# A change to a kernel

A Trainium2 kernel in raw Bass. Each change is traced through the code before it is run; then its result is given, and at the end why.

## The inputs

From the reference program:

~~~python
D_MODEL = 1024
BATCH = 1
SEQ = 1024
DEPTH = 1
DEC_BATCH = 8
DEC_SEQ = 1
PAST_LEN = 256
PAGE_SIZE = 128
N_HEADS = 8
HEAD_DIM = 64
ATT_WIDTH = N_HEADS * HEAD_DIM
IDX_HEADS = 4
IDX_DIM = 64
TOPK_MAX = 256
Q_BLOCK = 128
N_BUCKETS = 32
MAX_DISTANCE = 128
SSM_WIDTH = 512
GROUP = 16
N_GROUPS = SSM_WIDTH // GROUP
STATE_DIM = 64
DT_MIN = 0.001
DT_MAX = 0.1
D_FF = 4 * D_MODEL
CONV_W = 3
EPS = 1e-6
SPLITS = (ATT_WIDTH, ATT_WIDTH, ATT_WIDTH, IDX_HEADS * IDX_DIM, IDX_DIM, IDX_HEADS, SSM_WIDTH, D_MODEL, D_MODEL)
IN_WIDTH = sum(SPLITS)
kernel_name = "dsa_s5_gated_hybrid_step"
~~~

The reference program's inputs, by name, type and shape:

~~~text
x_prompt: float32 [1, 1024, 1024]
x_sample: float32 [8, 1, 1024]
cache_k: float32 [1, 20, 128, 8, 64]
cache_v: float32 [1, 20, 128, 8, 64]
cache_kidx: float32 [1, 20, 128, 64]
state_ssm_re: float32 [1, 8, 32, 64]
state_ssm_im: float32 [1, 8, 32, 64]
state_conv: float32 [1, 8, 2, 8192]
page_table: int32 [8, 2]
rel_bias: float32 [32, 8]
w_in: float32 [1, 1024, 4420]
g_pre_mix: float32 [1, 1024]
g_post_mix: float32 [1, 1024]
lam_re: float32 [1, 32, 64]
lam_im: float32 [1, 32, 64]
log_dt: float32 [1, 32]
b_re: float32 [1, 32, 64, 16]
b_im: float32 [1, 32, 64, 16]
c_re: float32 [1, 32, 16, 64]
c_im: float32 [1, 32, 16, 64]
d_skip: float32 [1, 512]
w_glu: float32 [1, 512, 512]
b_glu: float32 [1, 512]
w_att_out: float32 [1, 512, 1024]
w_ssm_out: float32 [1, 512, 1024]
w_o: float32 [1, 1024, 1024]
g_pre_ffn: float32 [1, 1024]
g_post_ffn: float32 [1, 1024]
w_up: float32 [1, 1024, 8192]
conv_w: float32 [1, 3, 8192]
conv_b: float32 [1, 8192]
w_down: float32 [1, 4096, 1024]
~~~

## The kernel

This version passes the check below. Parts that the changes do not touch are left out, as marked.

~~~python
from collections import namedtuple
from contextlib import ExitStack
import itertools
import math
import numpy as np
import concourse.bass as bass
from concourse import mybir
ALU = mybir.AluOpType
ACT = mybir.ActivationFunctionType
AX = mybir.AxisListType
F32 = mybir.dt.float32
F32R = mybir.dt.float32r
I32 = mybir.dt.int32
P = 128
# ... lines 15 to 17 left out
NS = 8
# ... lines 19 to 25 left out
JH, ID = 4, 64
TOPK = 256
PAST, PAGE = 256, 128
SK = PAST + 1
STOPK = SK // 4
# ... lines 31 to 45 left out
def project(pe, ps, slot, wh, wl, xh, xl, kt, m=P, first=True, last=True, cs=range(3)):
# ... lines 47 to 52 left out
def thirds(ps, slot, m=P):
# ... lines 54 to 72 left out
class SsmParameters:
# ... lines 74 to 99 left out
    def load_small(self, sp, g):
        for q, src in enumerate((g.lam_re, g.lam_im)):
            for half in range(2):
                sp.dma_start(self.lam_st[:, q, half, :], src).then_inc(self.par_in, 16)
# ... lines 104 to 108 left out
    def load_large(self, sp, g):
# ... lines 110 to 112 left out
        for q, (lo_, hi_) in enumerate(((g.c_re, g.c_im), (g.c_im, g.c_re))):
            for half, src in enumerate((lo_, hi_)):
                sp.dma_start(self.c_st[:, q, :, half * ST:(half + 1) * ST],
# ... lines 116 to 121 left out
        ps = g.ps
# ... lines 123 to 128 left out
        ps = g.ps
# ... lines 130 to 136 left out
        ps, steps = g.ps, [0]
        def step(ins):
            ins.then_inc(self.steps, 1)
            steps[0] += 1
            dve.wait_ge(self.steps, steps[0])
# ... lines 142 to 211 left out
        for dst, bank in ((self.c_x, 3), (self.c_s, 2)):
# ... lines 213 to 242 left out
def phase_mix(nc, g):
    GB, NBATCH = 4, NG // 4
    US0 = 32
    with ExitStack() as ctx:
        sb = lambda n, s, d=F32: ctx.enter_context(nc.sbuf_tensor("j_" + n, s, d))
        ps, par = g.ps, g.par
# ... lines 249 to 368 left out
        def _(sp):
# ... lines 370 to 427 left out
            for v in range(NU):
# ... lines 429 to 449 left out
                if v == 1:
                    par.load_large(sp, g)
                    for q, parts in enumerate(((g.state_re, g.state_im), (g.state_im, g.state_re))):
                        for half, src in enumerate(parts):
                            rows = src.rearrange("s g p -> (s g) p").rearrange("(t r) p -> r t p", r=P)
                            sp.dma_start(st[:, :, q, half * ST:(half + 1) * ST], rows).then_inc(st_in, 16)
# ... lines 456 to 469 left out
                if v == UK:
                    sp.wait_ge(last_copied, 1)
                    for half, (pd, sd) in enumerate(((g.ssm_re_prompt, g.ssm_re_sample), (g.ssm_im_prompt, g.ssm_im_sample))):
                        cs = slice(half * ST, (half + 1) * ST)
# ... lines 474 to 477 left out
                    sp.dma_start(g.kidx_prompt.rearrange("(i p) c -> p i c", p=P),
                                 kw_tok[:, 0:NT, 0:ID]).then_inc(kw_out, 16)
                    sp.dma_start(g.kidx_sample, kw_tok[0:NS, NT, 0:ID]).then_inc(kw_out, 16)
# ... lines 481 to 493 left out
            def step(ins):
                ins.then_inc(pool_step, 1)
                steps[0] += 1
                pool.wait_ge(pool_step, steps[0])
# ... lines 498 to 568 left out
        def _(act):
# ... lines 570 to 602 left out
            def evacuate(v, c):
# ... lines 604 to 607 left out
                if kind == "kw":
                    act.activation(g.kiT2[ID:P, cs], ps[0:ID, t % 2, 0:CH], ACT.Copy)
                if kind in ("u", "v") and c == 0:
# ... lines 611 to 613 left out
                    elif kind == "v":
# ... lines 615 to 768 left out
        def _(dve):
            steps = [0]
            def step(ins):
                ins.then_inc(dve_step, 1)
                steps[0] += 1
                dve.wait_ge(dve_step, steps[0])
# ... lines 775 to 791 left out
            def search(n):
                for _ in range(n):
# ... lines 794 to 798 left out
                    elif b >= 0:
# ... lines 800 to 820 left out
            def accumulate(s):
# ... lines 822 to 824 left out
                for e in range(2):
                    w = kw_tok[:, i, ID + h0 + e:ID + h0 + e + 1]
# ... lines 827 to 932 left out
        def _(pe):
# ... lines 934 to 999 left out
            def score(s):
# ... lines 1001 to 1005 left out
                pe.matmul(ps[:, 6, 0:n], g.qiT[0:ID, h0 // 2, i * P:(i + 1) * P], g.kwT[0:ID, c:c + n],
                          start=True, stop=True)
                pe.matmul(ps[:, 7, 0:n], g.qiT[ID:P, h0 // 2, i * P:(i + 1) * P], g.kiT2[ID:P, c:c + n],
# ... lines 1009 to 1094 left out
            def y_products(b):
                s = b % 2
                pe.wait_ge(x_ready, b + 1)
                pe.wait_ge(mi_in, 16 * L * (b + 1))
                if b == 0:
                    pe.wait_ge(st_copied, 1)
                for q in range(GB):
                    o = ps[:, 3, q * P:(q + 1) * P]
                    pe.matmul(o, u[:, q, 0:P], mi[:, q, :], start=True, stop=False)
                    pe.matmul(o, xall[:, q, 0:NC], cl[:, s, q, 1:L + 1, :].rearrange("p l c -> p (l c)"),
                              start=False, stop=True)
                for q in range(GB):
                    o = ps[0:NS, 5, q * GC:(q + 1) * GC]
                    pe.matmul(o, u[:, q, P:P + NS], mi[:, q, P - GC:P], start=True, stop=False)
                    mm = pe.matmul(o, x0[:, :, b * GB + q], cl[:, s, q, 1, :], start=False, stop=True)
                mm.then_inc(y_done, 1)
            def y_turn(b):
                pe.wait_ge(y_gelu, b + 1)
                if b:
                    pe.wait_ge(y_copied, b)
                else:
                    pe.wait_ge(tok_copied, 4)
                for l in range(L):
                    pe.transpose(psf[0:GB * GC, 6 * BANK + l * P:6 * BANK + (l + 1) * P], y[:, l, :], g.ident[:, :])
                pe.transpose(ps[0:GB * GC, 3, 0:NS], ys, g.ident[0:NS, 0:NS]).then_inc(y_turned, 1)
            def q_turn():
                pe.wait_ge(evac, 3 * UK)
                pe.wait_ge(x_ready, NBATCH)
                for m in range(4):
                    mm = pe.transpose(ps[0:NS, 2, m * P:(m + 1) * P], g.qT[:, m, NP:T], g.ident[:, :])
                mm.then_inc(q_turned, 1)
            def last_turn():
                pe.wait_ge(x1_ready, 1)
                pe.transpose(ps[0:NG, 4, 0:P], x_last, g.ident[:, :])
                for t in range(2):
                    mm = pe.transpose(ps[:, 5, t * P:(t + 1) * P],
                                      x1[:, 4 * t:4 * t + 4, :].rearrange("p s g -> p (s g)"), g.ident[:, :])
                mm.then_inc(last_turned, 1)
            pe.wait_ge(ident_in, 16)
            for i in range(3):
                x_turn(i)
            for v, c in thirds_of:
                third(v, c)
            turn(len(turned_units) - 1)
DIST = 383
def bucket_of_distance():
    exact = NB // 2
    def bucket(n):
        return n if n < exact else min(NB - 1, exact + int(math.log(n / exact) / math.log(128 / exact) * (NB - exact)))
    return [bucket(max(n, 0)) for n in range(1024)]
def phase_attention(nc, g, mix_sems):
    with ExitStack() as ctx:
        sb = lambda n, s, d=F32: ctx.enter_context(nc.sbuf_tensor("t_" + n, s, d))
        ps, sem = g.ps, lambda n: g.sem("t_" + n)
        psf = ps[:, :, :].rearrange("p b c -> p (b c)")
        NLG = 4
        NPAIR = NT * H // 2
        TB, TRING, YB = 4, 3, 7
        vv = sb("v", [P, NT, AW])
        mask01 = sb("mask01", [P, P + 2 * P])
        mb = sb("mb", [P, 2, NP])
        lg = sb("lg", [P, NLG, NP])
        pt = sb("pt", [P, 2, 2, NP])
        rq = sb("rq", [P, 2, 2, HD])
        rb = sb("rb", [P, 2, P])
        yn = sb("yn", [P, 2, P])
        qm, wcol, wtmp, m8 = (sb("qm", [P, NS // 2, NS * JH]), sb("wcol", [NS * JH, 1]), sb("wtmp", [NS * JH, NS]),
                              sb("m8", [NS, 8]))
        kx_st = sb("kx", [P, 2, NS, ID])
        sc32, sel = kx_st[0:NS * JH, :, :, :].rearrange("p q b c -> p (q b c)")[:, 0:SK], g.sel
        mx, nmx, den, rden = (sb(n, [P, NT * H]) for n in ("mx", "nmx", "den", "rden"))
        v0_in, v_in, m_ready, mb_done = (sem(n) for n in ("v0_in", "v_in", "m_ready", "mb_done"))
        s_done, l_done, nmx_done, e_done, r_done, rq_done, turned, y_done, yn_done, yh_done, yl_done = (
            sem(n) for n in ("s_done", "l_done", "nmx_done", "e_done", "r_done", "rq_done", "turned", "y_done",
                             "yn_done", "yh_done", "yl_done"))
        pt_done = [sem(f"pt_done{e}") for e in range(2)]
        tab_in, kx_in, next_in, kept = (sem(n) for n in ("tab_in", "kx_in", "next_in", "kept"))
        qm_ready, ix_turned, ix_copied, ix_w, ix_read, ix_done, ix_ready, ix_summed, ix_taken, ix_step = (
            sem("ix_" + n) for n in ("qm_ready", "turned", "copied", "w", "read", "done", "ready", "summed",
                                     "taken", "step"))
        const_in = sem("const_in")
        nc.clear_and_free_semaphores(mix_sems)
        block = ctx.enter_context(nc.Block())
        IX = 9
        ROUNDS = STOPK // 8
        masks = [mask01[:, 0:P], mask01[:, P:3 * P]] + list(g.mask)
        SPREAD = 2
        halves = [k for n in range(NPAIR)
                  for k in [(n, e, f) for f in range(1 + (n // 4 >= 4)) for e in range(2)] + [(n, 0, SPREAD)]]
        turn_no = {k: t for t, k in enumerate(halves)}
# ... lines 1185 to 1191 stand in the diff
            return sum(1 for k in halves[:turn_no[n, e, f] + 1] if copier(*k) == copier(n, e, f))
        def half(n, e, f):
            js = blocks(n, f)
            return pt[:, n % 2, e, js[0] * P:(js[-1] + 1) * P], ps[:, bank(turn_no[n, e, f]), 0:len(js) * P]
        def blocks(n, f):
            i = n // 4
            return range(4 * f, min(i + 1, 4 * f + 4))
        def bank(t):
            return TB + t % TRING
        @block.sync
        def _(sp):
            v_tok = g.v_prompt.rearrange("(i p) c -> p i c", p=P)
            sp.dma_start(g.table[:, :], g.page_table.rearrange("b n -> (b n)").unsqueeze(0)).then_inc(tab_in, 16)
            sp.dma_start(vv[:, 0:1, :], v_tok[:, 0:1, :]).then_inc(v0_in, 16)
            for dst, src in ((g.jsel[ID:ID + JH, :], g.c_jsel), (g.ownT32[:, :], g.c_own32)):
                sp.dma_start(dst, src).then_inc(const_in, 16)
            sp.wait_ge(tab_in, 16)
            for b in range(NS):
                if b == 2:
                    sp.dma_start(vv[:, 1:NT, :], v_tok[:, 1:NT, :]).then_inc(v_in, 16)
                for q in range(2):
                    page = sp.value_load(g.table[0:1, 2 * b + q:2 * b + q + 1], min_val=0, max_val=g.cache_k.shape[0] - 1)
                    sp.dma_start(kx_st[:, q, b, :], g.cache_kidx[bass.ds(page, 1), :, :].rearrange(
                        "a p c -> p (a c)")).then_inc(kx_in, 16)
            for n, (dst, src) in enumerate((
                    (g.own[:, :], g.c_own), (g.ownT64[0:NS * H, :], g.c_own64),
                    (g.ownT64[NS * H:P, :], g.c_own64), (g.hsel[0:NS * H, :], g.c_headsel), (g.hsel[NS * H:P, :], g.c_headsel),
                    (g.rel_s[:, :], g.rel_bias), (g.onehot_s[:, :], g.c_onehot_s),
                    (g.gT[:, :, :], g.d_g), (g.w_glu_st[:, :, :], g.w_glu.rearrange("(k p) n -> p k n", p=P)))):
                sp.dma_start(dst, src).then_inc(next_in, 16)
            sp.dma_start(g.b_l[:, :], g.b_glu.rearrange("(m p) -> p m", p=P), allow_slow_non_contiguous=True).then_inc(next_in, 16)
            sp.wait_ge(kx_in, 16 * 2 * NS)
            sp.wait_ge(next_in, 16 * 10)
        @block.gpsimd
        def _(pool):
            def mask_bias(n, e):
                i, m = divmod(n, 4)
                w, near = (i + 1) * P, min(2 * P, (i + 1) * P)
                if n:
                    pool.wait_ge(l_done, 2 * n + e - 1)
                if m == 0 and w > near:
                    pool.tensor_copy(mb[:, e, 0:w - near], masks[i][:, 0:w - near])
                pool.tensor_tensor(mb[:, e, w - near:w], masks[i][:, w - near:w], g.t8[:, 2 * m + e, 2 * P - near:],
                                   ALU.add).then_inc(mb_done, 1)
            pool.wait_ge(m_ready, 1)
            mask_bias(0, 0)
            mask_bias(0, 1)
            pool.memset(qm[:, :, :], 0.0).then_inc(kept, 1)
            pool.tensor_copy(g.sqi[:, :, :], g.qiT[:, :, NP:T]).then_inc(kept, 1)
            pool.tensor_copy(g.skw[:, :], g.kwT[:, NP:T]).then_inc(kept, 1)
            for n in range(NPAIR):
                if n + 1 < NPAIR:
                    mask_bias(n + 1, 0)
                    mask_bias(n + 1, 1)
                pool.wait_ge(r_done, 2 * n + 2)
                if n >= 2:
                    pool.wait_ge(turned, turn_no[n - 2, 0, SPREAD] + 1)
                pool.tensor_copy(rq[:, n % 2, :, :], over(rden[:, 2 * n:2 * n + 2], HD)).then_inc(rq_done, 1)
        @block.scalar
        def _(act):
            def probs(n, e):
                k, w = 2 * n + e, (n // 4 + 1) * P
                act.wait_ge(nmx_done, k + 1)
                act.activation(lg[:, k % NLG, 0:w], lg[:, k % NLG, 0:w], ACT.Exp,
                               bias=nmx[:, k:k + 1], accum_out=den[:, k:k + 1]).then_inc(e_done, 1)
            def pt_copy(n, e, f):
                dst, src = half(n, e, f)
                act.wait_ge(turned, turn_no[n, e, f] + 1)
                if n >= 2:
                    act.wait_ge(y_done, n - 1)
                act.activation(dst, src, ACT.Copy).then_inc(pt_done[0], 1)
            def r_copy(n):
                act.wait_ge(turned, turn_no[n, 0, SPREAD] + 1)
                if n >= 2:
                    act.wait_ge(yn_done, n - 1)
                act.activation(rb[:, n % 2, :], r_cols(n), ACT.Copy).then_inc(pt_done[0], 1)
            def y_high(n):
                i, m = divmod(n, 4)
                act.wait_ge(yn_done, n + 1)
                act.activation(g.ya_h[:, m, i * P:(i + 1) * P], yn[:, n % 2, :], ACT.Copy).then_inc(yh_done, 1)
            def index_keys(half):
                act.wait_ge(ix_turned, 2)
                act.activation(g.kxT[:, 2 * half:2 * half + 2, 0:PAST], ps[:, 1 + 2 * half, :].rearrange("p (b k) -> p b k", b=2),
                               ACT.Copy).then_inc(ix_copied, 1)
            for n in range(NPAIR + 4):
                if n == IX + 1:
                    index_keys(0)
                    index_keys(1)
                if n < NPAIR:
                    probs(n, 0)
                if 1 <= n < NPAIR + 1:
                    pt_copy(n - 1, 0, 0)
                if n < NPAIR:
                    probs(n, 1)
                if 1 <= n < NPAIR + 1 and (n - 1) // 4 >= 4:
                    pt_copy(n - 1, 0, 1)
                    pt_copy(n - 1, 1, 1)
                if 1 <= n < NPAIR + 1:
                    r_copy(n - 1)
                if 3 <= n < NPAIR + 3:
                    y_high(n - 3)
        @block.vector
        def _(dve):
            dve.memset(mask01[:, P:2 * P], 0.0)
            dve.tensor_scalar(mask01[:, 0:P], g.nci[:, :], HIDE, None, ALU.mult)
            dve.tensor_scalar(mask01[:, 2 * P:3 * P], g.nci[:, :], HIDE, None, ALU.mult).then_inc(m_ready, 1)
            def logits(n, e):
                k, w = 2 * n + e, (n // 4 + 1) * P
                dve.wait_ge(s_done, k + 1)
                dve.wait_ge(mb_done, k + 1)
                if n >= 2:
                    dve.wait_ge(turned, turn_no[n - 2, e, 1 if (n - 2) // 4 >= 4 else 0] + 1)
                dve.tensor_tensor_reduce(out=lg[:, k % NLG, 0:w], in0=psf[:, e * 1024:e * 1024 + w],
                                         in1=mb[:, e, 0:w], scale=0.125, scalar=-3.0e38, op0=ALU.add, op1=ALU.max,
                                         accum_out=mx[:, k:k + 1]).then_inc(l_done, 1)
                dve.wait_ge(l_done, k + 1)
                dve.tensor_scalar(nmx[:, k:k + 1], mx[:, k:k + 1], -1.0, None, ALU.mult).then_inc(nmx_done, 1)
            def recip(n, e):
                k = 2 * n + e
                dve.wait_ge(e_done, k + 1)
                dve.reciprocal(rden[:, k:k + 1], den[:, k:k + 1]).then_inc(r_done, 1)
            def pt_copy(n):
                dst, src = half(n, 1, 0)
                dve.wait_ge(turned, turn_no[n, 1, 0] + 1)
                if n >= 2:
                    dve.wait_ge(y_done, n - 1)
                dve.tensor_copy(dst, src).then_inc(pt_done[1], 1)
            def y_norm(n):
                dve.wait_ge(y_done, n + 1)
                if n >= 2:
                    dve.wait_ge(yh_done, n - 1)
                    dve.wait_ge(yl_done, n - 1)
                dve.wait_ge(pt_done[0], copies(n, 0, SPREAD))
                dve.tensor_tensor(yn[:, n % 2, :], y_cols(n), rb[:, n % 2, :], ALU.mult).then_inc(yn_done, 1)
            def y_low(n):
                i, m = divmod(n, 4)
                dve.wait_ge(yh_done, n + 1)
                o = g.ya_h[:, m, i * P:(i + 1) * P]
                dve.tensor_tensor(g.ya_l[:, m, i * P:(i + 1) * P], yn[:, n % 2, :], o.bitcast(F32),
                                  ALU.subtract).then_inc(yl_done, 1)
            def spread_queries(e, j):
                r0, h0 = (j % 2) * ID, e * ID
                dst = qm[h0:h0 + ID, :, :].rearrange("p m n -> p (m n)")
                o = e * JH + j
                dve.tensor_copy(dst[:, o:o + (NS * JH + 2 * JH) * (NS // 2 - 1) + 1:NS * JH + 2 * JH],
                                g.sqi[r0:r0 + ID, j // 2, e::2]).then_inc(qm_ready, 1)
            def own_key(e):
                dve.tensor_copy(g.kxT[e * ID:(e + 1) * ID, :, PAST:SK], g.skw[0:ID, e::2].unsqueeze(2)).then_inc(qm_ready, 1)
            steps = [0]
            def step(ins):
                ins.then_inc(ix_step, 1)
                steps[0] += 1
                dve.wait_ge(ix_step, steps[0])
            def index_weights():
                dve.wait_ge(ix_w, 1)
                step(dve.tensor_tensor(wtmp[:, :], ps[0:NS * JH, 3, 0:NS], g.ownT32[:, :], ALU.mult))
                dve.tensor_reduce(wcol[:, :], wtmp[:, :], AX.X, ALU.add).then_inc(ix_read, 1)
                dve.wait_ge(ix_read, 1)
                dve.wait_ge(ix_done, 1)
                dve.tensor_scalar(sc32, ps[0:NS * JH, 1, 0:SK], 0.0, wcol[:, 0:1], ALU.max, ALU.mult).then_inc(ix_ready, 1)
            def index_sum():
                dve.wait_ge(ix_summed, 1)
                dve.tensor_copy(sel[:, :], ps[0:NS, 3, 0:SK]).then_inc(ix_taken, 1)
                dve.wait_ge(ix_taken, 1)
            def take_largest():
                step(dve.max(m8[:, :], sel[:, :]))
                step(dve.match_replace(out=sel[:, :], in_to_replace=m8[:, :], in_values=sel[:, :], imm_value=TAKEN))
            for n in range(NPAIR + 4):
                if n < NPAIR:
                    logits(n, 0)
                    logits(n, 1)
                if 1 <= n < NPAIR + 1:
                    pt_copy(n - 1)
                if n < NPAIR:
                    recip(n, 0)
                    recip(n, 1)
                if n >= 4:
                    y_low(n - 4)
                if 2 <= n < NPAIR + 2:
                    y_norm(n - 2)
                if n == 0:
                    dve.wait_ge(kept, 3)
                if n < 2 * JH:
                    spread_queries(*divmod(n, JH))
                elif n < 2 * JH + 2:
                    own_key(n - 2 * JH)
                elif n == IX + 3:
                    index_weights()
                elif n == IX + 5:
                    index_sum()
                elif IX + 6 <= n < IX + 6 + ROUNDS:
                    take_largest()
                elif n == IX + 6 + ROUNDS:
                    dve.tensor_scalar(sel[:, :], sel[:, :], -3.2e38, HIDE, ALU.is_gt, ALU.mult)
        @block.tensor
        def _(pe):
            def scores(n):
                i, m = divmod(n, 4)
                w = (i + 1) * P
                if n:
                    pe.wait_ge(l_done, 2 * n)
                for c in range(0, w, BANK):
                    nc_ = min(BANK, w - c)
                    for e in range(2):
                        r = e * HD
                        mm = pe.matmul(psf[:, e * 1024 + c:e * 1024 + c + nc_], g.qT[r:r + HD, m, i * P:(i + 1) * P],
                                       g.kT[r:r + HD, m, c:c + nc_], start=True, stop=True)
                        if c + nc_ == w:
                            mm.then_inc(s_done, 1)
            def ring_free(t):
                if t >= TRING:
                    was = halves[t - TRING]
                    pe.wait_ge(pt_done[copier(*was)], copies(*was))
            def turn(n):
                for f in range(1 + (n // 4 >= 4)):
                    for e in range(2):
                        k, t = 2 * n + e, turn_no[n, e, f]
                        if f == 0:
                            pe.wait_ge(e_done, k + 1)
                        ring_free(t)
                        for q, j in enumerate(blocks(n, f)):
                            mm = pe.transpose(ps[:, bank(t), q * P:(q + 1) * P], lg[:, k % NLG, j * P:(j + 1) * P],
                                              g.ident[:, :])
                        mm.then_inc(turned, 1)
            def spread(n):
                pe.wait_ge(rq_done, n + 1)
                ring_free(turn_no[n, 0, SPREAD])
                pe.matmul(r_cols(n), rq[:, n % 2, :, :].rearrange("p e d -> p (e d)"), g.ident[:, :],
                          start=True, stop=True).then_inc(turned, 1)
            def weigh(n):
                i, m = divmod(n, 4)
                for f in range(1 + (i >= 4)):
                    for e in range(2):
                        pe.wait_ge(pt_done[copier(n, e, f)], copies(n, e, f))
                if n == 0:
# ... lines 1427 to 1434 stand in the diff
                        mm = pe.matmul(y_cols(n)[r:r + HD, :], vv[:, j, h * HD:(h + 1) * HD],
                                       pt[:, n % 2, e, j * P:(j + 1) * P], start=(j == 0), stop=(j == i),
                                       skip_group_check=True)
                mm.then_inc(y_done, 1)
            def index_turn(half):
                if half == 0:
                    pe.wait_ge(kx_in, 16 * 2 * NS)
                for m in range(2):
                    for q in range(2):
                        b = 4 * half + 2 * m
                        mm = pe.transpose(ps[:, 1 + 2 * half, (2 * m + q) * P:(2 * m + q + 1) * P],
                                          kx_st[:, q, b:b + 2, :].rearrange("p b c -> p (b c)"), g.ident[:, :])
                mm.then_inc(ix_turned, 1)
            def index_scores():
                pe.wait_ge(ix_copied, 2)
                pe.wait_ge(const_in, 16 * 2)
                pe.wait_ge(qm_ready, 2 * JH + 2)
                pe.matmul(ps[0:NS * JH, 3, 0:NS], g.jsel[ID:ID + JH, :], g.skw[ID:ID + JH, :], start=True, stop=True).then_inc(ix_w, 1)
                for m in range(NS // 2):
                    mm = pe.matmul(ps[0:NS * JH, 1, 0:SK], qm[:, m, :], g.kxT[:, m, :], start=(m == 0), stop=(m == NS // 2 - 1))
                mm.then_inc(ix_done, 1)
            def index_sum():
                pe.wait_ge(ix_ready, 1)
                pe.matmul(ps[0:NS, 3, 0:SK], g.ownT32[:, :], sc32, start=True, stop=True).then_inc(ix_summed, 1)
            for n in range(NPAIR + 2):
                if n == 4 * NT // 2:
                    pe.wait_ge(ix_taken, 1)
                if n < NPAIR:
                    scores(n)
                if n >= 2:
                    weigh(n - 2)
                if 1 <= n < NPAIR + 1:
                    turn(n - 1)
                    spread(n - 1)
                if n == IX:
                    index_turn(0)
                    index_turn(1)
                elif n == IX + 2:
                    index_scores()
                elif n == IX + 4:
                    index_sum()
def phase_late(nc, g):
    BH = NS * H
    NTH = 3 * 4
    with ExitStack() as ctx:
        sb = lambda n, s, d=F32: ctx.enter_context(nc.sbuf_tensor("a_" + n, s, d))
        ps, sem = g.ps, lambda n: g.sem("a_" + n)
        gT, wst = g.gT, g.w_glu_st
        wh, wl = sb("wh", [P, 4, SW], F32R), sb("wl", [P, 4, SW], F32R)
        with ExitStack() as after_gate:
            late_v = after_gate.enter_context(nc.sbuf_tensor("a_late_v", [P, 4, 2, AW], F32))
        xh, xl = sb("xh", [P, 4, T], F32R), sb("xl", [P, 4, T], F32R)
        sg = sb("sg", [P, 2, T])
        kk, prod = sb("k", [P, 2, 2, AW]), sb("prod", [P, 2, AW])
        first_v = sb("v", [P, 4, 2, AW])
        qs, ks, vs = (sb(n, [NS, AW]) for n in ("qs", "ks", "vs"))
        pick, q_h, q_l = sb("pick", [NS, NS, P], F32R), sb("q_h", [NS, AW], F32R), sb("q_l", [NS, AW], F32R)
        one, gs0 = sb("one", [BH, 1]), sb("gs0", [P, T])
        lgT = sb("lgT", [P, 2, BH])
        self8, self64, selfc = sb("self8", [NS, H]), sb("self64", [BH, H]), sb("selfc", [BH, 1])
        lg, dmsk = sb("lg", [BH, SK]), sb("dmsk", [BH, SK])
        rel_rep = lg[0:NB, 0:NS * H].rearrange("p (b h) -> p b h", h=H)
        mx, nmx, den, rden = (sb(n, [BH, 1]) for n in ("mx", "nmx", "den", "rden"))
        pself = sb("pself", [BH, NS])
        DIAG = BH + H
        pT = sb("pT", [P, NS * BH + NS * DIAG])
        psT = sb("psT", [NS, BH])
        yb = prod[:, 0, :]
        yf = sb("yf", [P, 4, NS])
        own, ownT64, hsel, rel_t, onehot = g.own, g.ownT64, g.hsel, g.rel_s, g.onehot_s
        row_in, gs_in = sem("row_in"), sem("gs_in")
        k_in = [sem(f"k_in{i}") for i in range(2)]
        v_in = [sem(f"v_in{b}") for b in range(NS)]
        w_hi, w_lo, x_hi, x_lo, third, sig, gated, y_hi, y_lo = (
            sem(n) for n in ("w_hi", "w_lo", "x_hi", "x_lo", "third", "sig", "gated", "y_hi", "y_lo"))
        zero, picked, setup, one_set, q_hi, q_lo = (sem(n) for n in ("zero", "picked", "setup", "one_set", "q_hi", "q_lo"))
        q_spread, k_used, lgt_ready, lg_done, self_ready, self_done, self_read, msk_done, msk_read = (
            sem(n) for n in ("q_spread", "k_used", "lgt_ready", "lg_done", "self_ready", "self_done", "self_read",
                             "msk_done", "msk_read"))
        nmx_done, exp_done, p_ready, p_turned, p_copied, y_done, y_own, y_summed, dv = (
            sem(n) for n in ("nmx_done", "exp_done", "p_ready", "p_turned", "p_copied", "y_done", "y_own", "y_summed", "dve_step"))
        block = ctx.enter_context(nc.Block())
        def q_bank(b):
            return (7, 3, 6)[b % 3]
        def v_page(b, q):
            return first_v[:, b, q, :] if b < 4 else late_v[:, b - 4, q, :]
        @block.sync
        def _(sp):
            for dst, src in ((qs, g.d_qs), (ks, g.k_sample), (vs, g.v_sample)):
                sp.dma_start(dst[:, :], src).then_inc(row_in, 16)
            for b in range(NS):
                pages = [sp.value_load(g.table[0:1, 2 * b + q:2 * b + q + 1], min_val=0, max_val=g.cache_k.shape[0] - 1)
                         for q in range(2)]
                if b >= 2:
                    sp.wait_ge(k_used, b - 1)
                for q in range(2):
                    sp.dma_start(kk[:, b % 2, q, :], g.cache_k[bass.ds(pages[q], 1), :, :].rearrange(
                        "a p c -> p (a c)")).then_inc(k_in[b % 2], 16)
                if b == 1:
                    for m in range(2):
                        g.mw.load(sp, g, m)
            sp.dma_start(gs0[:, :], g.d_gates[:, 8, :]).then_inc(gs_in, 16)
            for b in range(4, NS):
                pages = [sp.value_load(g.table[0:1, 2 * b + q:2 * b + q + 1], min_val=0, max_val=g.cache_v.shape[0] - 1)
                         for q in range(2)]
                if b == 4:
                    sp.wait_ge(third, NTH)
                for q in range(2):
                    sp.dma_start(v_page(b, q), g.cache_v[bass.ds(pages[q], 1), :, :].rearrange(
                        "a p c -> p (a c)")).then_inc(v_in[b], 16)
        @block.gpsimd
        def _(pool):
            def load_v(b):
                pages = [pool.value_load(g.table[0:1, 2 * b + q:2 * b + q + 1], min_val=0, max_val=g.cache_v.shape[0] - 1)
                         for q in range(2)]
                for q in range(2):
                    pool.dma_start(v_page(b, q), g.cache_v[bass.ds(pages[q], 1), :, :].rearrange(
                        "a p c -> p (a c)")).then_inc(v_in[b], 16)
            def y_low(m):
                pool.wait_ge(y_hi, m + 1)
                pool.tensor_tensor(g.ys_l[:, m, :], sg[:, m % 2, :], g.ys_h[:, m, :].bitcast(F32), ALU.subtract).then_inc(y_lo, 1)
            def w_low(m):
                cs = slice(m * P, (m + 1) * P)
# ... lines 1558 to 1560 left out
            pool.tensor_copy(pick[:, :, :], over(own[:, NS * JH::H], P)).then_inc(picked, 1)
# ... lines 1562 to 1576 left out
        def _(act):
# ... lines 1578 to 1614 left out
            for q in range(2):
                act.activation(pT[:, q * NS * BH:q * NS * BH + NS * DIAG].rearrange("p (b x) -> p b x", x=DIAG)[:, :, 0:H],
                               ps[:, 6, PAST + q * BH:PAST + (q + 1) * BH].rearrange("p (b h) -> p b h", h=H), ACT.Copy)
            act.activation(psT[:, :], ps[0:NS, 6, PAST + 2 * BH:PAST + 3 * BH], ACT.Copy).then_inc(p_copied, 1)
        @block.vector
        def _(dve):
            steps = [0]
            def step(ins):
                ins.then_inc(dv, 1)
                steps[0] += 1
                dve.wait_ge(dv, steps[0])
# ... lines 1626 to 1650 left out
            dve.tensor_copy(dmsk[:, :], ps[0:BH, 5, 0:SK]).then_inc(msk_read, 1)
# ... lines 1652 to 1670 left out
            dve.scalar_tensor_tensor(out=lg[:, 0:PAST], in0=ps[0:BH, 6, 0:PAST], scalar=0.125, in1=dmsk[:, 0:PAST],
                                     op0=ALU.mult, op1=ALU.add)
            step(dve.scalar_tensor_tensor(out=lg[:, PAST:SK], in0=selfc[:, :], scalar=0.125, in1=dmsk[:, PAST:SK],
# ... lines 1674 to 1679 left out
            dve.tensor_scalar(pself[:, :], ownT64[0:BH, :], lg[:, PAST:SK], None, ALU.mult).then_inc(p_ready, 1)
# ... lines 1681 to 1687 left out
            yw = ps[:, 6, PAST + 3 * BH:PAST + 3 * BH + 4 * NS].rearrange("p (m b) -> p m b", m=4)
# ... lines 1689 to 1692 left out
        def _(pe):
# ... lines 1694 to 1712 left out
            def self_dots():
                pe.wait_ge(self_ready, 1)
                pe.matmul(ps[0:BH, 4, 0:H], own[:, NS * JH:], self8[:, :], start=True, stop=True).then_inc(self_done, 1)
            pe.wait_ge(setup, 1)
            pe.matmul(ps[0:BH, 5, 0:SK], lg[0:NB, 0:NS * H], onehot[:, :], start=True, stop=False)
            pe.matmul(ps[0:BH, 5, 0:SK], own[:, NS * JH:], g.sel[:, :], start=False, stop=True).then_inc(msk_done, 1)
# ... lines 1719 to 1741 left out
            for q in range(2):
                pe.transpose(ps[:, 6, PAST + q * BH:PAST + (q + 1) * BH], lg[:, q * P:(q + 1) * P], g.ident[0:BH, 0:BH])
            pe.transpose(ps[0:NS, 6, PAST + 2 * BH:PAST + 3 * BH], pself[:, :], g.ident[0:BH, 0:BH]).then_inc(p_turned, 1)
# ... lines 1745 to 1758 left out
            for m in range(4):
                o = PAST + 3 * BH + m * NS
# ... lines 1761 to 1816 left out
    ps, sem = g.ps, lambda n: g.sem("m_" + n)
# ... lines 1818 to 1938 left out
def last_stages(nc, g):
    ps, sem = g.ps, lambda n: g.sem("f_" + n)
# ... lines 1941 to 2587 left out
    def tensor(pe):
# ... lines 2589 to 2594 left out
        def half(j, o, e, c):
# ... lines 2596 to 2604 left out
        def product(j, o, e):
            pe.wait_ge(w_lo, no_lo(j, o))
            half(j, o, e, 0)
            half(j, o, e, 1).then_inc(prod_done, 1)
# ... lines 2609 to 2671 left out
        def turn_x(i):
# ... lines 2673 to 2676 left out
            elif i:
# ... lines 2678 to 2691 left out
        def out_tiles():
# ... lines 2693 to 2705 left out
            for i in range(LEAD, 9):
                pe.wait_ge(z_done, i - 2)
                for k in range(KD):
# ... lines 2709 to 2711 left out
                    elif i == 8:
# ... lines 2713 to 2715 left out
        def downs(it):
            p = it % 3
            pe.wait_ge(t_lo, 8 + it * 2 + 2)
            for m in range(8):
# ... lines 2720 to 2724 left out
                elif d == 1:
# ... lines 2726 to 2863 left out
def build(nc, ins, outs):
# ... lines 2865 to 2881 left out
    with ExitStack() as ctx:
        g.ps = ctx.enter_context(nc.psum_tensor("ps", [P, 8, BANK], F32))
        g.ident = place(ctx, "ident", [P, P])
        g.cw, g.conv0 = place(ctx, "cw", [P, 4, FT]), place(ctx, "conv0", [P, FT, NS])
        with ExitStack() as branches:
            with ExitStack() as att:
# ... lines 2888 to 2905 left out
                g.sqi, g.skw = right("sqi", [P, 2, NS]), right("skw", [68, NS])
                g.own, g.ownT32, g.ownT64 = right("own", [NS, NS * JH + NS * H]), right("ownT32", [NS * JH, NS]), right("ownT64", [P, NS])
                g.hsel, g.jsel = right("hsel", [P, H]), right("jsel", [P, NS * JH])
                g.rel_s, g.onehot_s = right("rel_s", [NB, H]), right("onehot_s", [NB, SK])
                g.b_l = right("b_l", [P, 4])
                with ExitStack() as before_gate:
                    g.gT = place(before_gate, "gT", [P, 4, T], F32, "right")
                    g.w_glu_st = place(before_gate, "w_glu_st", [P, 4, SW], F32, "right")
                    g.sel = place(before_gate, "sel", [NS, SK], F32, "right")
                    g.kxT = place(before_gate, "kxT", [P, NS // 2, SK], F32, "right")
# ... lines 2916 to 2922 left out
def shape_constants():
# ... lines 2924 to 2927 left out
    return {
# ... lines 2929 to 2933 left out
        "c_onehot_s": bucket(PAST - np.arange(SK)),
        "c_own": np.concatenate([np.repeat(own, JH, 1), np.repeat(own, H, 1)], 1),
        "c_own32": np.repeat(own, JH, 0),
        "c_own64": np.repeat(own, H, 0),
        "c_headsel": np.tile(np.eye(H, dtype=f), (NS, 1)),
        "c_jsel": np.tile(np.eye(JH, dtype=f), (1, NS)),
    }
_INS = ["x_prompt", "x_sample", "page_table", "rel_bias"] + PER_LAYER
_OUTS = [
    ("y_prompt", (NP, D), (1, NP, D)), ("y_sample", (NS, D), (NS, 1, D)),
    ("k_prompt", (NP, AW), (1, 1, NP, H, HD)), ("v_prompt", (NP, AW), (1, 1, NP, H, HD)),
    ("kidx_prompt", (NP, ID), (1, 1, NP, ID)),
# ... lines 2946 to 2948 left out
    ("kidx_sample", (NS, ID), (1, NS, 1, ID)),
# ... lines 2950 to 2964 left out
~~~

## The check

Each version is built for the chip and then run in the instruction-level simulator with its race detector on. The run must end, and the outputs must be finite and agree with the reference within bounds. A version can fail by a data race, a semaphore race, a deadlock, NaN or inf, wrong values, a read of memory that it has not written, or a refusal by the build. The simulator fills memory that was never written with NaN and refuses most reads of bytes that still belong to an earlier tile.

## Change 1, to the kernel above

~~~diff
--- before.py
+++ after.py
@@ -1185,7 +1185,7 @@
         def copier(n, e, f):
             return 1 if (e, f) == (1, 0) else 0
         def y_cols(n):
-            return ps[:, YB, 0:P]
+            return ps[:, YB, (n % 2) * P:(n % 2 + 1) * P]
         def r_cols(n):
             return ps[:, bank(turn_no[n, 0, SPREAD]), 0:P]
         def copies(n, e, f):
@@ -1427,8 +1427,8 @@
                     pe.wait_ge(v0_in, 16)
                 if n == 4:
                     pe.wait_ge(v_in, 16)
-                if n >= 1:
-                    pe.wait_ge(yn_done, n)
+                if n >= 2:
+                    pe.wait_ge(yn_done, n - 1)
                 for j in range(i + 1):
                     for e in range(2):
                         r, h = e * HD, 2 * m + e
~~~

### Trace

1. Hunks in order.
 - `y_cols(n)` moves from `ps[:, YB, 0:P]` to `ps[:, YB, (n % 2) * P:(n % 2 + 1) * P]`. With YB = 7 this is bank 7, columns 0:128 or 128:256, on all partitions. It is written in `weigh` and read in `y_norm`.
 - In `weigh`, the wait on `yn_done` goes from `n` (for n >= 1) to `n - 1` (for n >= 2).

2. Shape and space. The highest column is 256 of 512, so the slice stays in bank 7 (2 KiB). The attention phase uses psf 0:2048 (banks 0 to 3) for scores, and banks 4 to 6 for the ring with `TB + t % TRING`. Columns 128:256 of bank 7 therefore have no other user here. The `[r:r + HD, :]` slice still starts at partition 0 or 64. This closes.

3. Are the bytes of one slot safe? `weigh(n)` waits for `yn_done >= n - 1`, so `y_norm(n-2)`, the last reader of the same parity, has finished. For n = 2 the wait is 1, meaning `y_norm(0)` is done. For n = 31 it is 30, meaning `y_norm(29)` is done. No byte overlap arises.

4. Accumulation bits. `start=(j == 0)` clears the bits of the whole bank in the quadrants written. Groups e = 0 and e = 1 lie in different quadrants (partitions 0-63 and 64-127). All matmuls of pair n-1 precede those of n on the queue, and matmuls complete in program order. Clearing bits leaves the finished data of pair n-1 intact, so the values survive.

5. Can PE write bank 7 for pair n while VectorE reads bank 7 for pair n-1? `y_norm(n-1)` waits for `y_done >= n`, pair n-1's own product. The removed wait ordered `weigh(n)` behind it. The Trainium skill's PSUM page says TensorE writing and VectorE reading one bank × quadrant at once is a collision even on disjoint columns. Another wait must supply the order.

6. Waits on PE before `weigh(1)`, at PE trip 3.
 - `scores(3)` waits for `l_done >= 6`, which is `logits(2, 1)` in VectorE trip 2.
 - `weigh(1)` waits for `pt_done[1] >= 2`, which is `pt_copy(1)`, also VectorE trip 2.
 - VectorE trip 2 runs logits(2,0), logits(2,1), pt_copy(1), recip(2,0), recip(2,1), then `y_norm(0)`. Both awaited events come before `y_norm(0)`, so neither proves that it ended.
 - The new code has no `yn_done` wait at n = 1.

7. Could ScalarE carry the order? `weigh(1)` waits for `pt_done[0] >= copies(1, 0, 0)` = 3: the copies (0,0,0), the spread of pair 0, and (1,0,0). `r_copy(0)` has no `yn_done` wait, and `pt_copy(1, 0, 0)` waits only for `turned`. In ScalarE trip 2 `pt_copy(1, 0, 0)` stands ahead of any `y_high`. No order on `y_norm(0)` comes from there.

8. Could the turns or the pool carry it? `turn(1)` and `spread(1)` at PE trip 2 need `e_done`, ring copies of pair 0, and `rq_done >= 2`. The last rests on `r_done >= 4`, recip(1) in VectorE trip 1. Pool's `mask_bias` waits on `l_done` only. Nothing reaches `y_norm(0)`.

9. Middle trip, n = 20, PE trip 22. `l_done >= 44` is logits(21) and `pt_done[1]` is pt_copy(20), both in VectorE trip 21 ahead of `y_norm(19)`. On ScalarE, the `pt_copy` calls of pair 20 follow `r_copy(19)` (`yn_done >= 18`) and `y_high(17)` (`yn_done >= 18`). The explicit wait gives 19, which is `y_norm(18)`. `y_norm(19)` remains unordered.

10. Last trip, n = 31, PE trip 33. There is no `scores`. `pt_copy(31)` in VectorE trip 32 precedes `y_norm(30)`, with the same gap.

11. Deadlock and counts. The wait was only lowered, each semaphore keeps its increments, and `y_done` still reaches 32. `rb` and `yn` keep their own guards: `r_copy` waits for `yn_done >= n - 1`, and `y_norm` waits for `yh_done` and `yl_done`. No cycle appears.

12. Weighing. Bytes, accumulation bits and progress hold. From pair 1 on, PE writes bank 7 with nothing ordering it against VectorE's read of the same bank and quadrants for the previous pair. After `pt_copy(1)` the two sit only two reciprocals apart on VectorE, so overlap is close at hand. The forecast is a race report for a PSUM bank conflict, first possible between `weigh(1)` and `y_norm(0)`.

Verdict before the run: it fails with a data race (chance of passing: 7 in 100).

### Result

The version failed with a data race.

~~~text
PsumBankConflict: PSUM bank conflict (core 0): DVE READ(ps) and the earlier PE WRITE(ps) both use PSUM bank 7, partitions 0-31, and nothing orders them: the earlier instruction is PE instruction #3203 and engine DVE is only synchronized with PE instructions through #3199.
Prior Instruction I-8513 :  PE Matmult wait:S[t_pt_done1]>=2 out=[dt.float32@ps_set+3712:[[4096, 64], [1, 128]]] in=[dt.float32@t_pt_set+2048:[[4096, 128], [1, 128]], dt.float32@t_v_set+128:[[4096, 128], [1, 64]]] start_tensor_calc=True stop_tensor_calc=True tile_size=(128, 64) tile_position=(0, 0) 
Current Instruction I-7655 : DVE TensorTensor wait:S[t_pt_done0]>=2 out=[dt.float32@t_yn_set:[[256, 128], [1, 128]]] in=[dt.float32@ps_set+3584:[[4096, 128], [1, 128]], dt.float32@t_rb_set:[[256, 128], [1, 128]]] op=AluOpType.mult  update:S[t_yn_done]++1
~~~

## Trying a fix

Steps 6 and 12 found this: PE I-8513 is `weigh(1)` writing at 3712, DVE I-7655 is `y_norm(0)` reading from 3584, both bank 7, partitions 0-31. Alternate pairs need separate banks; all eight are assigned, so the ring must yield bank 6.

~~~diff
--- before.py
+++ after.py
@@ -1150,5 +1150,5 @@
         NLG = 4
         NPAIR = NT * H // 2
-        TB, TRING, YB = 4, 3, 7
+        TB, TRING, YB = 4, 2, 6
         vv = sb("v", [P, NT, AW])
         mask01 = sb("mask01", [P, P + 2 * P])
@@ -1186,5 +1186,5 @@
             return 1 if (e, f) == (1, 0) else 0
         def y_cols(n):
-            return ps[:, YB, (n % 2) * P:(n % 2 + 1) * P]
+            return ps[:, YB + n % 2, 0:P]
         def r_cols(n):
             return ps[:, bank(turn_no[n, 0, SPREAD]), 0:P]
~~~

Pairs alternate over banks 6 and 7, and `yn_done >= n - 1` covers the last reader of the same bank. The ring keeps 4 and 5; `ring_free` and `bank` follow `TRING`. The new risk is a deadlock: `spread(n)` now waits for a copy of its own pair. That copy needs only `scores(n + 1)` and earlier events, already issued by PE, also around the index trips. No cycle is visible. Chance of passing: 91 in 100.

The patched version passed the check.

The run confirms the bank split and finds no deadlock; the patched version was not run on a chip. It cures the fault, giving up a ring slot and turning lookahead. "must yield bank 6" is false: restoring `yn_done >= n` also orders the accesses, though it takes back the loosened wait. "needs only `scores(n + 1)` and earlier events" omits `turn(n)`, which PE issues after `scores(n + 1)` but still before `spread(n)`. "now waits" is new only below pair 16; wide pairs already waited on an own copy.

## Why change 1 failed

The deciding rule, from the Trainium skill's PSUM page, is that a TensorE write and a VectorE read must be kept apart per bank × quadrant, even on disjoint columns. The passing kernel's `pe.wait_ge(yn_done, n)` held each product behind the previous pair's read. A chip would be harmed if the accesses overlap: that page measures the collision error and mostly wrong reads. This kernel on a chip: not run.

The trace in hindsight. Steps 5 and 6 decided it. Recounted: `l_done >= 6`, `copies(1, 0, 0)` = 3, `l_done >= 44` at PE trip 22, and `yn_done >= 30` for pair 31 all hold. The failing run settles the doubt whether ScalarE, the pool or the ring supplied an order at pair 1: none did. The same gap at pairs 20 and 31 is shown by the code only. The patched version passed with the loosened wait kept, which bears out steps 3 and 11 for bytes and progress. Step 12's "close at hand" timing is an estimate.

To carry over. When a PSUM buffer is doubled to loosen a wait, check whether both copies share a bank and quadrants; if they do, the looser wait protects the bytes but, unless some other wait orders the accesses, not the bank against use by two of TensorE, VectorE and ScalarE at once.
